# A change to a kernel

A Trainium2 kernel in raw Bass. Each change is traced through the code before it is run; then its result is given, and at the end why.

## The inputs

From the reference program:

~~~python
D_MODEL = 1024
BATCH = 1
SEQ = 1024
DEPTH = 1
D_MIX = D_MODEL
SSM_WIDTH = D_MIX // 2
SSM_GROUP = 16
SSM_GROUPS = SSM_WIDTH // SSM_GROUP
SSM_STATE = 64
MLA_HEADS = 4
QK_NOPE = 128
QK_ROPE = 64
QK_DIM = QK_NOPE + QK_ROPE
V_HEAD = 128
MLA_WIDTH = MLA_HEADS * V_HEAD
Q_LORA = 256
KV_LORA = 128
PLE_DIM = 256
ROPE_THETA = 10000.0
Q_BLOCK = 128
LN_EPS = 1e-5
RMS_EPS = 1e-6
DT_MIN = 1e-3
DT_MAX = 1e-1
MAX_POS_OFFSET = 4096
DEEPNORM_ALPHA = (2 * DEPTH) ** 0.25
DEEPNORM_BETA = (8 * DEPTH) ** -0.25
IN_SPLITS = (SSM_WIDTH, SSM_WIDTH, Q_LORA, KV_LORA, QK_ROPE, MLA_WIDTH)
D_IN = sum(IN_SPLITS)
IN_SPLIT_POINTS = tuple(int(v) for v in np.cumsum(IN_SPLITS)[:-1])
GRID_W = 64
HEAD_DIM = 64
N_HEADS_DIL = 8
N_HEADS_NA = 8
WIDTH_DIL = N_HEADS_DIL * HEAD_DIM
WIDTH_NA = N_HEADS_NA * HEAD_DIM
DIL_PATTERNS = ((128, 1), (512, 4), (2048, 16))
QUERY_BLOCK = 64
NA_ROWS_MAX = 8
NA_COLS = 16
T5_BUCKETS = 32
T5_MAX_DISTANCE = 1024
D_FF = 2816
CONV_WIDTH = 3
def setup_inputs(seed=0):
    out = dict(first_inputs(seed))
    for name, value in second_inputs(seed + 1).items():
        if name != "x":
            out[name + "_2"] = value
    return out
def setup_inputs(seed=0):
    import zlib
    import numpy as np
    out = dict(_drawn_inputs(seed))
    spreads = {}
    factors = {'a_re': 64.0,
     'a_im': 64.0,
     'log_dt': 64.0,
     'b_re': 64.0,
     'b_im': 64.0,
     'c_re': 64.0,
     'c_im': 64.0,
     'b_glu': 8.0,
     'q_norm_g': 8.0,
     'kv_norm_g': 8.0,
     'g_mix_2': 8.0,
     'g_ffn_2': 3.758,
     'conv_b_2': 8.0,
     'g_final_2': 2.704}
    for name, (base, spread) in spreads.items():
        noise = np.random.default_rng([zlib.crc32(name.encode()), seed]).standard_normal(out[name].shape)
        drawn = base * np.exp(spread * noise) if base else spread * noise
        out[name] = __import__('jax').numpy.asarray(drawn.astype(out[name].dtype))
    for name, factor in factors.items():
        out[name] = (out[name] * factor).astype(out[name].dtype)
    return out
~~~

## The kernel

This version passes the check below. Parts that the changes do not touch are left out, as marked.

~~~python
import math
from contextlib import ExitStack
import numpy as np
import concourse.bass as bass
from concourse import mybir
F32 = mybir.dt.float32
I32 = mybir.dt.int32
F32R = mybir.dt.float32r
ALU = mybir.AluOpType
ACT = mybir.ActivationFunctionType
P = 128
SEQ = 1024
D = 1024
FT = D // P
BANK = 512
PAGE = 1024
RING = 4
PAGES, FRONT = 50, 12
# ... lines 19 to 23 left out
STEP = P // GC
# ... lines 25 to 28 left out
N_UP = 22
# ... lines 30 to 35 left out
VEC = {}
# ... lines 37 to 43 left out
def program(nc, t, out):
    with ExitStack() as ctx:
        sems = {}
        def S(name):
            if name not in sems:
                sems[name] = ctx.enter_context(nc.semaphore(name))
            return sems[name]
        front = ctx.enter_context(nc.sbuf_tensor("front", [P, FRONT * PAGE], F32))
        back = ctx.enter_context(nc.sbuf_tensor("back", [P, (PAGES - FRONT) * PAGE], F32))
        pages_at = nc.sbuf_base - PAGES * PAGE * 4
        def cols(a, b, parts=P):
            if b <= FRONT * PAGE:
                return front[0:parts, a:b]
            return back[0:parts, a - FRONT * PAGE:b - FRONT * PAGE]
        def rounded_pages(name, a, n):
            return [nc.alloc_sbuf_tensor_at(f"{name}_{k}", [P, PAGE], F32R, offset=pages_at + at * PAGE * 4)[:, :]
                    for k, at in enumerate(range(a, a + n) if isinstance(a, int) else a)]
        ps = ctx.enter_context(nc.psum_tensor("ps", [P, 8, BANK], F32))
        def sb(name, cols, dt=F32):
            return ctx.enter_context(nc.sbuf_tensor(f"sb_{name}", [P, cols], dt))
        def page(a, n=1, off=0):
            return cols(a * PAGE + off, (a + n) * PAGE + off)
        def pages(a, n):
            return page(a, n).rearrange("p (k t) -> p k t", k=n)
        def two(b):
            return ps[:, b:b + 2, :].rearrange("p a b -> p (a b)")
# ... lines 70 to 90 left out
        ring = pages(0, RING)
# ... lines 92 to 135 left out
        _pt = 36 * PAGE
        NPT = [[cols(_pt + 768 * k + 384 * i, _pt + 768 * k + 384 * (i + 1)) for i in range(2)] for k in range(2)]
        NB = cols(38 * PAGE, 41 * PAGE).rearrange("p (b i v r c) -> p b i v r c", b=2, i=2, v=2, r=16)
# ... lines 139 to 146 stand in the diff
        HH, HL = rounded_pages("h_high", 4, FT), rounded_pages("h_low", 42, FT)
        WR = rounded_pages("w_parts", 34, 4)
        WR_1 = rounded_pages("w_parts_1", 36, 4)
        MH, ML = rounded_pages("mix_high", (15, 46, 48, 49, 42, 43, 44, 45), 8), \
            rounded_pages("mix_low", (16, 17, 18, 19, 24, 25, 26, 27), 8)
# ... lines 152 to 160 stand in the diff
        na_min, na_sum, na_inv = sb("na_min", 8), sb("na_sum", 8), sb("na_inv", 8)
        dist_dram = nc.dram_tensor("bias_by_distance", (HEADS2, 1024), F32, kind="Internal").ap()
        conv = vec[:, VEC["conv_w"][0]:VEC["conv_w"][0] + 8 * N_UP]
        def pg(view, m):
            return view[:, m, :] if isinstance(m, int) else \
                view[:, bass.ds(m, 1), :].rearrange("p k t -> p (k t)")
        def one(view, m):
            return view[:, m:m + 1] if isinstance(m, int) else view[:, bass.ds(m, 1)]
# ... lines 169 to 173 left out
        block = ctx.enter_context(nc.Block())
# ... lines 175 to 186 left out
        def attention_pe(pe, A, bufs, items, per_turn, turns):
            SBUF, PTB = bufs
            n, step, used = len(items), 0, 0
# ... lines 190 to 232 left out
        def attention_dve(dve, A, bufs, items, per_turn, turns, scale, before):
            SBUF, PTB = bufs
            n, step, used = len(items), 0, 0
            for what in steps_of(items, per_turn, turns):
# ... lines 237 to 239 left out
                if isinstance(what, str):
                    _, dst, times = turns[int(what)]
# ... lines 242 to 516 left out
        def na_act(act):
            for u in range(NA_UNITS + OUT_LAG):
# ... lines 519 to 538 left out
                if o >= 0 and o % 4 == 3:
                    hp, half = divmod(o // 4, 2)
# ... lines 541 to 585 left out
        def norm_pe(pe, N, kts, src, ones_, centered, T, ready=None, parts=FT):
# ... lines 587 to 617 left out
        def sum_pe(pe, N, T):
            pe.wait_ge(S("tile_added"), added_to(N, ADDED[N] - 1))
            sum_tiles(pe, 0, ones[:], T[2], True, False)
            for k in range(ADDED[N], FT):
                pe.wait_ge(S("norm_square"), squares_to(N, k + 1))
# ... lines 623 to 629 stand in the diff
            return x[:, h * BANK:(h + 1) * BANK]
# ... lines 631 to 703 left out
        def rstd_dve(dve, N, kts, src, centered, T, between=None):
# ... lines 705 to 773 left out
        B_WOUT = 39
# ... lines 775 to 780 left out
        B_WOUT2 = B_MERGE + 24
# ... lines 782 to 791 stand in the diff
                sp.dma_start(ring[:, b % RING, 0:cols], src).then_inc(S(f"w_landed{b % RING}"), 16)
            def loads(base, first, srcs):
                for j, (src, cols) in enumerate(srcs):
                    if not (isinstance(first, int) and first + j < RING):
                        sp.wait_ge(S("w_used"), first + (j - RING + 1))
                    load(base + j, None, src, cols)
            def tile_of(w, m):
                return (w[bass.ds(m, 1)].rearrange("a p n -> (a p) n"), w.shape[2])
            def w_in_blocks(i):
                out_ = []
# ... lines 802 to 808 stand in the diff
            loads(B_UKV, B_UKV, [tile_of(t["w_ukv"], 0)])
            loads(B_UQ, B_UQ, [tile_of(t["w_uq"], m) for m in range(2)])
            loads(B_GLU, B_GLU, [tile_of(t["w_glu"], m) for m in range(2)])
            loads(B_PP, B_PP, [tile_of(t["w_pp"], m) for m in range(2)])
            def slot_free(b):
# ... lines 814 to 819 stand in the diff
                    name, count = slot_free(b0 + j)
                    sp.wait_ge(S(name), count)
                    load(b0 + j, None, src, cols)
                if its > 1:
                    kinds = KINDS[b0 - B_WOUT:b0 - B_WOUT + per]
                    more = {"w_split": kinds.count("split"), "raw_used": kinds.count("raw")}
                    with sp.Fori(1, its) as i:
                        for j, (src, cols) in enumerate(srcs(i)):
                            name, count = slot_free(b0 + per + j)
                            sp.wait_ge(S(name), i * more[name] + (count - more[name]))
                            load(b0 + j, None, src, cols)
# ... lines 831 to 855 left out
            for hp in range(4):
                if hp >= 2:
                    sp.wait_ge(S("na_scores_read"), 16 * (hp - 1))
                for i in range(2):
                    for r in range(16):
                        first = min(max(r - 4, 0), 8)
# ... lines 862 to 864 left out
            stage(B_MERGE, 12, 2, lambda i: [x for j in range(4) for x in (
# ... lines 866 to 874 stand in the diff
                    sp.dma_start(out[k * P:(k + 1) * P, h * BANK:(h + 1) * BANK], half_of(X4[:, k, :], h))\
                        .then_inc(S("out_written"), 16)
            sp.wait_ge(S("out_written"), 16 * 2 * FT)
# ... lines 878 to 883 left out
        def _(pool):
# ... lines 885 to 931 left out
            for k in range(4):
# ... lines 933 to 935 left out
                pool.tensor_tensor(ML[k], GS[:, k, :], MH[k].bitcast(F32), ALU.subtract).then_inc(S("gs_split"), 1)
            pool.wait_ge(S("mla_out"), 32)
            pool.dma_start(PT_IN, t["pT"].rearrange("(k p) t -> p k t", p=P)).then_inc(S("p_landed"), 16)
# ... lines 939 to 946 stand in the diff
                parts = WR_1 if b < B_V1 else WR
                pool.tensor_tensor(parts[n % 2], raw, zero[:, 0:1].to_broadcast((P, PAGE)), ALU.add)\
                    .then_inc(S("w_high"), 1)
                pool.wait_ge(S("w_high"), i * more + (n + 1))
                pool.tensor_tensor(parts[2 + n % 2], raw, parts[n % 2].bitcast(F32),
                                   ALU.subtract).then_inc(S("w_split"), 1)
            def split_stage(b0, per, its):
                kinds = KINDS[b0 - B_WOUT:b0 - B_WOUT + per]
                for j in range(per):
                    if kinds[j] == "split":
                        split(b0 + j)
                if its > 1:
                    with pool.Fori(1, its) as i:
                        for j in range(per):
                            if kinds[j] == "split":
                                split(b0 + j, i, per)
# ... lines 963 to 985 left out
            def gate_first(u):
# ... lines 987 to 996 left out
                if u % 4 == 1:
                    ins.then_inc(S("w_high" if u < 26 else "w_split"), 1)
            na_pool(pool, lambda u: gate_first(u) if 22 <= u < 30 else None)
            pool.wait_ge(S("na_out"), NA_UNITS)
            for b in range(1, 12):
                split(B_MERGE + b)
# ... lines 1003 to 1009 stand in the diff
        def _(act):
            act.dma_start(small[:, 0:3 * PAIRS], t["ssm"][:, 0:3 * PAIRS]).then_inc(S("vec_landed"), 16)
# ... lines 1012 to 1018 stand in the diff
            act.dma_start(dsk[0:GC, :], t["dsk"]).then_inc(S("consts_landed"), 16)
# ... lines 1020 to 1031 left out
            def z(tile, dst, func):
                act.wait_ge(S("z_tile"), tile + 1)
                src = two(2 * (tile % 2))
                if tile < 4:
                    dst = dst.rearrange("p (s n) -> p n s", s=STEP)
# ... lines 1037 to 1128 left out
            def high(k, ready, count, src):
# ... lines 1130 to 1156 left out
            for what in MIX_ACT:
# ... lines 1158 to 1161 left out
                elif what == "copy":
                    act.wait_ge(S("norm_spread"), norms_to("rms_mix"))
# ... lines 1164 to 1170 stand in the diff
                    src = two(2 * (m % 2))
                    if m < 4 and A == "na":
                        act.activation(QN2[:, m, :].rearrange("p (m r c) -> p m r c", m=8, c=8), by_tile(src),
                                       ACT.Copy, scale=HD ** -0.5).then_inc(S("na_qk_free"), 1)
                    elif m < 4:
                        act.activation(DQ[:, m, :].rearrange("p (b r j) -> p b r j", b=8, r=4),
                                       src.rearrange("p (b j r) -> p b r j", b=8, r=4),
                                       ACT.Copy, scale=HD ** -0.5).then_inc(S("dil_qk_free"), 1)
                    else:
                        keys = K2 if A == "na" else DK
                        act.activation(keys[:, m - 4, :], src, ACT.Copy).then_inc(S(f"{A}_qk_free"), 1)
                ada_read(a0, 8)
# ... lines 1183 to 1189 stand in the diff
                act.wait_ge(S("na_v_tiles"), j + 1)
                act.activation(VTR[:, j, :].rearrange("p (m r c) -> p m r c", m=8, c=8), by_tile(two(2 * j)), ACT.Copy)\
# ... lines 1192 to 1197 left out
            def merge_body(i):
                for j in range(4):
                    for half in range(2):
                        act.wait_ge(S("gate_tile"), i * 8 + (2 * j + half + 1))
# ... lines 1202 to 1206 left out
            merge_body(1)
# ... lines 1208 to 1220 stand in the diff
                act.activation(HH[k], HV2[:, k, :], ACT.Identity, scale=gains[:, 8 + k:9 + k], bias=ada[:, 24 + k:25 + k])\
                    .then_inc(S("h_high"), 1)
            for k in range(FT):
# ... lines 1224 to 1260 stand in the diff
                ffn_high(kk)
# ... lines 1262 to 1266 left out
        def _(dve):
# ... lines 1268 to 1330 left out
            for m in (1, 2, 4):
                last = slice(m, m + 1)
# ... lines 1333 to 1531 left out
                dve.tensor_tensor(HL[k], H4[:, k % 4, :], HH[k].bitcast(F32), ALU.subtract).then_inc(S("h_split"), 1)
# ... lines 1533 to 1539 left out
            def low(base, src, ready=None, tiles=range(FT)):
# ... lines 1541 to 1569 left out
            def merge_body(i):
                for j in range(4):
# ... lines 1572 to 1576 left out
                    dve.tensor_tensor(a, a, two(4), ALU.mult).then_inc(S("branch_read"), 1)
                    dve.tensor_tensor(b, b, two(6), ALU.mult).then_inc(S("branch_read"), 1)
                    dve.wait_ge(S("branch_read"), i * 8 + (2 * j + 2))
                    dve.tensor_tensor(pg(MRG, i * 4 + j), a, b, ALU.add).then_inc(S("gate_used"), 1)
# ... lines 1581 to 1587 stand in the diff
                                         ALU.mult, ALU.add).then_inc(S("x3_ready"), 1)
                if m < ADDED["rms_ffn"]:
                    square_dve(dve, "rms_ffn", m, TEMPS_5)
# ... lines 1591 to 1628 stand in the diff
                                                 ALU.mult, ALU.add).then_inc(S("x4_ready"), 1)
                if N_UP + 4 <= kk < N_UP + 8:
# ... lines 1631 to 1649 left out
        def _(pe):
# ... lines 1651 to 1681 left out
            def products(bank, w_high, w_low, high, low, give_back=None, ready=None, low_ready=None, between=None,
                         step=None):
# ... lines 1684 to 1705 left out
            def tile3(bank, slot, give_back=None, waits=None, between=None, step=None):
                ready = None if waits is None else lambda k: pe.wait_ge(S("h_split"), waits + k + 1)
                return products(bank, WR[slot], WR[2 + slot], HH, HL, give_back, ready, None, between, step)
            def with_ada(tiles, base, a0, done, free, rhs, ready=None):
                for m in range(*tiles):
# ... lines 1711 to 1714 left out
                    tile(2 * (m % 2), b % RING, rhs, ready=ready if m == 0 else None, give_back=m > 0,
# ... lines 1716 to 1722 stand in the diff
                     lambda k: pe.wait_ge(S("norm_ready"), tiles_to("ln_emb", k + 1)))
# ... lines 1724 to 1794 left out
            pe.sem_inc(S("w_used"), 1)
# ... lines 1796 to 1804 left out
            pe.sem_inc(S("w_used"), 1)
# ... lines 1806 to 1815 left out
            pe.sem_inc(S("w_used"), 1)
# ... lines 1817 to 1827 left out
                    pe.sem_inc(S("w_used"), 1)
# ... lines 1829 to 1842 left out
                    pe.sem_inc(S("w_used"), 1)
# ... lines 1844 to 1912 left out
                    tile3(2 * (m % 2), n % 2, "w_used" if m else None,
                          between=(lambda: ada_column(a0 + m - 1, "raw_used")) if m else None)\
# ... lines 1915 to 1943 left out
                pe.sem_inc(S("w_used"), 1)
# ... lines 1945 to 1987 left out
            pe.sem_inc(S("w_used"), 1)
            pe.wait_ge(S("gate_free"), 16)
            def wo2_body(i):
                first = isinstance(i, int) and i == 0
# ... lines 1992 to 1997 left out
                    tile3(2 * (j % 2), n % 2, None if start else "w_used", 2 * FT if start else None)\
# ... lines 1999 to 2003 left out
            pe.sem_inc(S("w_used"), 1)
            sum_pe(pe, "rms_ffn", TEMPS_5)
            def up_first():
                for late in (False, True):
                    for m in range(2):
                        n = nth(B_UP + m)
                        pe.wait_ge(S("w_split"), n + 1)
                        for k in range(FT):
                            pe.wait_ge(S("h_split" if late else "h_high"), 3 * FT + k + 1)
                            for w_ in (0,) if late else (0, 2):
                                for nt in range(2):
                                    mm = pe.matmul(ps[:, 2 * m + nt, :], WR[n % 2 + w_][:, k * P:(k + 1) * P],
                                                   (HL if late else HH)[k][:, nt * BANK:(nt + 1) * BANK],
                                                   start=not late and k == 0 and w_ == 0, stop=late and k == FT - 1)
                                    if late and m and k == 0 and nt == 0:
                                        mm.then_inc(S("w_used"), 1)
# ... lines 2020 to 2044 stand in the diff
                for q, (w_, x_) in enumerate(((0, 0), (0, 4), (2, 0))):
# ... lines 2046 to 2051 left out
            def down_ready(kk):
                pe.wait_ge(S("w_split"), nth(B_DOWN + kk // 2) + 1)
                pe.wait_ge(S("ffn_split"), kk + 1)
# ... lines 2055 to 2061 stand in the diff
                    mm = down(kk, m, (0, 1))
# ... lines 2063 to 2077 left out
def kernel(**inputs):
# ... lines 2079 to 2087 left out
    def cols(v):
        return v.reshape(-1, P).T
# ... lines 2090 to 2104 left out
    p_ = _np.arange(P)
# ... lines 2106 to 2153 left out
        "w_up": tiled(alternate(g["w_up_2"][0][:, :N_UP * P], g["w_up_2"][0][:, N_UP * P:])),
# ... lines 2155 to 2167 left out
~~~

## The check

Each version is built for the chip and then run in the instruction-level simulator with its race detector on. The run must end, and the outputs must be finite and agree with the reference within bounds. A version can fail by a data race, a semaphore race, a deadlock, NaN or inf, wrong values, a read of memory that it has not written, or a refusal by the build. The simulator fills memory that was never written with NaN and refuses most reads of bytes that still belong to an earlier tile.

## Change 1, to the kernel above

~~~diff
--- before.py
+++ after.py
@@ -139,8 +139,11 @@
         COLM = cols(41 * PAGE, 41 * PAGE + 24)
         VTR = pages(16, 4)
         MRG, GT = pages(20, FT), pages(38, 2)
-        ACTV, UPB = pages(12, N_UP), pages(38, 4)
-        TEMPS_4 = (page(38), page(39), page(40))
+        ACTV, UPB, UPC = pages(20, 6), pages(38, 2), pages(18, 2)
+        ACT_BACK = [42, 43, 44, 45, 46, 47, 48, 49, 28, 29, 30, 31, 26, 27, 18, 19]
+        BACK_GROUPS = ((0, 4), (4, 4), (8, 4), (12, 2), (14, 2))
+        U2_, P1_, U3_, S2_ = (cols(26 * PAGE + BANK * k, 26 * PAGE + BANK * (k + 1)) for k in range(4))
+        TEMPS_4 = (page(38), page(39), page(16))
         TEMPS_5 = (page(28), page(29), page(30))
         HV, HV2, H4 = pages(24, FT), pages(20, FT), pages(16, 4)
         X3, X4 = pages(12, FT), pages(4, FT)
@@ -152,9 +155,22 @@
         UH, UL = rounded_pages("u_high", (12, 13, 14, 20, 21, 22, 23, 40), 8), \
             rounded_pages("u_low", (16, 17, 18, 19, 24, 25, 26, 27), 8)
         GATE_FIRST = rounded_pages("gate_first", 20, 2)
-        AR = rounded_pages("ffn_parts", 42, 8)
+        AR = rounded_pages("ffn_parts", (32, 33, 40, 41, 12, 13, 14, 15), 8)
+        WR_UP = rounded_pages("up_parts", (16, 17, 34, 36, 35, 37), 6)
+        def rounded(name, a, n):
+            return nc.alloc_sbuf_tensor_at(name, [P, n * PAGE], F32R, offset=pages_at + a * PAGE * 4)[:, :]
+        def quarter(view, k, t):
+            return view[:, 4 * k:4 * k + 4, t * BANK:(t + 1) * BANK]
+        def of_half(x):
+            return x.rearrange("p (k t) -> p k t", k=4)
+        T_SUM = [of_half(page(a, 2)) for a in (30, 40, 14)]
+        T_HIGH = [of_half(rounded(f"t_high{i}", a, 2)) for i, a in enumerate((28, 32, 12))] + \
+            [quarter(rounded("t_high3", 4, 4).rearrange("p (k t) -> p k t", k=4), 0, 1)]
+        T_LOW = [of_half(rounded(f"t_low{i}", a, 2)) for i, a in enumerate((30, 40, 14))] + \
+            [quarter(rounded("t_low3", 42, 4).rearrange("p (k t) -> p k t", k=4), 0, 1)]
         BH = rounded_pages("branch_high", (12, 13, 14, 15, 32, 33, 40, 41), 8)
         BL = rounded_pages("branch_low", (28, 29, 30, 31, 16, 17, 18, 19), 8)
+        act_spill = nc.dram_tensor("activations", (16, P, SEQ), F32, kind="Internal").ap()
         x_spill = nc.dram_tensor("residual", (D, SEQ), F32, kind="Internal").ap()\
             .rearrange("(k p) t -> p k t", p=P)
         relb, gains, zero = sb("relb", 8), sb("gains", 16), sb("zero", 1)
@@ -623,7 +639,7 @@
                 sum_tiles(pe, 0, ones[:], T[k % 2], False, k == FT - 1).then_inc(S("norm_square_used"), 1)
             pe.wait_ge(S("norm_rstd"), norms_to(N))
             spread_tiles(pe, T[2][:, 256:512]).then_inc(S("norm_spread"), 1)
-        FINAL_SUM, FINAL_STD = (0, 6), page(41)
+        FINAL_SUM, FINAL_STD = (0, 6), page(17)
         FINAL_SPREAD = (ps[:, 2:4, 0:256], ps[:, 4:6, 0:256])
         FINAL_SQUARES = [page(38 + m // 2)[:, m % 2 * BANK:m % 2 * BANK + BANK] for m in range(4)]
         def half_of(x, h):
@@ -782,10 +798,45 @@
         B_UP = B_WOUT2 + 8
         B_DOWN = B_UP + 2 * N_UP
         KINDS = ["split", "raw"] * 16 + (["split"] * 4 + ["split", "raw"] * 8) * 2 + \
-            ["split"] * (24 + 8 + 2 * N_UP + N_UP)
+            ["split"] * (24 + 8 + 4) + ["summed"] * (2 * N_UP - 4) + ["split"] * N_UP
         assert len(KINDS) == B_DOWN + N_UP - B_WOUT
+        FIRST = 2
+        UP_ORDER = []
+        for n_ in range(FIRST, N_UP):
+            UP_ORDER += [(n_, p_) for p_ in (1, 6, 2, 7, 5, 4)]
+            if n_ > FIRST:
+                UP_ORDER.insert(-5, (n_ - 1, 3))
+        UP_ORDER.append((N_UP - 1, 3))
+        UP_AT = {x: i for i, x in enumerate(UP_ORDER)}
+        N_PARTS = len(UP_ORDER)
         def nth(b):
-            return KINDS[:b - B_WOUT].count(KINDS[b - B_WOUT])
+            return KINDS[:b - B_WOUT].count(KINDS[b - B_WOUT]) + (N_PARTS if b >= B_DOWN else 0)
+        SPLIT_UP = nth(B_UP + 2 * FIRST - 1) + 1
+        def multiplied(n, p):
+            return 2 * FIRST + UP_AT[n, p] + 1
+        dve_order = [("t", 1), ("t", 2), ("t", 4), ("t", 3), ("left_v", 0), ("right_v", 0), ("left_g", 0), ("right_g", 0),
+                     ("s1", 2), ("left_v", 1), ("right_v", 1), ("s4", 2), ("left_g", 1), ("right_g", 1), ("c11", 2),
+                     ("s1", 3), ("c22", 2)]
+        act_order = [("v", 0), ("g", 0), ("gelu", 0), ("v", 1), ("p1", 2), ("g", 1), ("u2", 2), ("gelu", 1), ("u3", 2)]
+        for n_ in range(FIRST + 1, N_UP + 1):
+            dve_order += [("s4", n_)] * (n_ < N_UP) + [("left_g", n_ - 1), ("right_g", n_ - 1), ("c12", n_ - 1)] + \
+                [("left_v", n_ - 1), ("right_v", n_ - 1)] + [("c11", n_), ("s1", n_ + 1), ("c22", n_)]
+            act_order += [("c21", n_ - 1), ("g", n_ - 1)] + [("p1", n_)] * (n_ < N_UP) + \
+                [("gelu", n_ - 1), ("v", n_ - 1), ("u2", n_), ("u3", n_)]
+        dve_order.remove(("s1", N_UP))
+        UP_DVE = {x: i + 1 for i, x in enumerate(dve_order)}
+        UP_ACT = {x: i + 1 for i, x in enumerate(act_order)}
+        def centred_up(n, h):
+            return UP_ACT["vg"[h], n]
+        def up_weights(n, p):
+            value, gate = (ring[:, (B_UP + 2 * n + j) % RING, :] for j in range(2))
+            return {1: value[:, 0:BANK], 7: value[:, 0:BANK], 2: value[:, BANK:], 3: value[:, BANK:],
+                    5: gate[:, 0:BANK], 4: gate[:, BANK:], 6: S2_}[p]
+        def up_bank(n):
+            return 4 * (n % 2)
+        def act_at(kk):
+            at = kk % N_UP
+            return ACTV[:, (16 + at) % 6, :] if at < 6 else page(ACT_BACK[at - 6])
         @block.sync
         def _(sp):
             def load(b, q, src, cols=PAGE):
@@ -802,7 +853,7 @@
                 for j in range(4):
                     out_ += [tile_of(t["w_in"], i * 4 + j), tile_of(t["w_ada"], i * 4 + j)]
                 return out_
-            sp.wait_ge(S("x_landed3"), 16)
+            sp.wait_ge(S("landed3"), 16)
             loads(0, 0, w_in_blocks(0))
             with sp.Fori(1, 4) as i:
                 loads(0, i * 8, w_in_blocks(i))
@@ -814,6 +865,9 @@
                 o = b - RING
                 if o < B_WOUT:
                     return "w_used", o + 1
+                if KINDS[o - B_WOUT] == "summed":
+                    n, half = divmod(o - B_UP, 2)
+                    return "w_split", SPLIT_UP + UP_AT[n, 4 if half else 3] + 1
                 return ("w_split" if KINDS[o - B_WOUT] == "split" else "raw_used"), nth(o) + 1
             def stage(b0, per, its, srcs):
                 for j, (src, cols) in enumerate(srcs(0)):
@@ -866,9 +920,16 @@
                 tile_of(t["w_gates"], i * 8 + 2 * j), tile_of(t["w_gates"], i * 8 + (2 * j + 1)),
                 tile_of(t["w_branch"], i * 4 + j))])
             stage(B_WOUT2, 4, 2, lambda i: [tile_of(t["w_out_2"], i * 4 + j) for j in range(4)])
-            stage(B_UP, 4, N_UP // 2, lambda i: [tile_of(t["w_up"], i * 4 + j) for j in range(4)])
-            stage(B_DOWN, 4, 5, lambda i: [tile_of(t["w_down"], i * 4 + j) for j in range(4)])
-            stage(B_DOWN + 20, 2, 1, lambda i: [tile_of(t["w_down"], 20 + j) for j in range(2)])
+            stage(B_UP, 4, 1, lambda i: [tile_of(t["w_up"], j) for j in range(4)])
+            for n in range(FIRST, N_UP):
+                stage(B_UP + 2 * n, 2, 1, lambda i: [tile_of(t["w_up"], 2 * n + j) for j in range(2)])
+                if 4 <= n < 20:
+                    sp.wait_ge(S("ffn_ready"), n - 3)
+                    sp.wait_ge(S("spilled"), 32 + 16 * (n - 4))
+                    sp.dma_start(act_spill[n - 4], ACTV[:, (n - 4) % 6, :]).then_inc(S("spilled"), 16)
+            for b in range(N_UP):
+                at = b // 11 * 11 + (b % 11 + 8) % 11
+                stage(B_DOWN + b, 1, 1, lambda i: [tile_of(t["w_down"], at)])
             for h in range(2):
                 for k in range(FT):
                     sp.wait_ge(S("norm_ready"), tiles_to("final", 8 * h + k + 1))
@@ -939,8 +1000,10 @@
             def split(b, i=0, per=0):
                 n, more = nth(b), KINDS[b - B_WOUT:b - B_WOUT + per].count("split")
                 pool.wait_ge(S(f"w_landed{b % RING}"), i * (16 * per // RING) + 16 * (b // RING + 1))
-                if (n >= 2 or per) and b < B_DOWN + 2:
+                if (n >= 2 or per) and b < B_DOWN:
                     pool.wait_ge(S("w_used"), i * more + (B_WOUT + n - 1))
+                elif B_DOWN <= b < B_DOWN + 2:
+                    pool.wait_ge(S("up_tile"), 2 * FIRST + N_PARTS - 4 + 2 * (b - B_DOWN))
                 elif b >= B_DOWN + 2:
                     pool.wait_ge(S("down_used"), 2 * (b - B_DOWN) - 2)
                 raw = ring[:, b % RING, :]
@@ -1003,7 +1066,22 @@
             for b in range(12):
                 split(B_MERGE + 12 + b)
             split_stage(B_WOUT2, 4, 2)
-            split_stage(B_UP, 4, N_UP // 2)
+            for b in range(4):
+                split(B_UP + b)
+            for s, (n, p) in enumerate(UP_ORDER):
+                parts, src = WR_UP[s % 6], up_weights(n, p)
+                pool.wait_ge(S("w_high"), SPLIT_UP + s + 1)
+                pool.tensor_tensor(parts[:, BANK:], src, parts[:, 0:BANK].bitcast(F32), ALU.subtract)\
+                    .then_inc(S("w_split"), 1)
+                if p == 1:
+                    a11, a21, a22 = up_weights(n, 1), up_weights(n, 5), up_weights(n, 4)
+                    gate = B_UP + 2 * n + 1
+                    pool.wait_ge(S(f"w_landed{gate % RING}"), 16 * (gate // RING + 1))
+                    pool.wait_ge(S("w_split"), SPLIT_UP + s + 1)
+                    pool.tensor_tensor(a11, a11, a21, ALU.subtract).then_inc(S("up_sum"), 1)
+                    pool.wait_ge(S("up_sum"), 2 * (n - FIRST) + 1)
+                    pool.wait_ge(S("up_dve"), UP_DVE["s4", n - 1] if n > FIRST else UP_DVE["t", 3])
+                    pool.tensor_tensor(S2_, a22, a11, ALU.subtract).then_inc(S("up_sum"), 1)
             for b in range(B_DOWN, B_DOWN + N_UP):
                 split(b)
         @block.scalar
@@ -1012,7 +1090,7 @@
             act.dma_start(vec[:], t["vec"]).then_inc(S("vec_landed"), 16)
             for h in range(4):
                 act.dma_start(XN[:, 2 * h:2 * h + 2, :], t["xT"].rearrange("(k p) t -> p k t", p=P)
-                              [:, 2 * h:2 * h + 2, :]).then_inc(S(f"x_landed{h}"), 16)
+                              [:, 2 * h:2 * h + 2, :]).then_inc(S(f"landed{h}"), 16)
             act.dma_start(ident[:], t["ident"]).then_inc(S("consts_landed"), 16)
             act.dma_start(BC, t["ssm"][:, 3 * PAIRS:].rearrange("p (i q c) -> p i q c", i=4, q=PAIRS))\
                 .then_inc(S("consts_landed"), 16)
@@ -1164,7 +1242,7 @@
                     act.activation(quarters(RSTD_MIX), ps[:, 0:4, 0:256], ACT.Copy).then_inc(S("norm_stat_read"), 1)
                 else:
                     (biased if what[0] == "y" else mixed_high)(what[1])
-            act.dma_start(x_spill, HV).then_inc(S("x2_spilled"), 16)
+            act.dma_start(x_spill, HV).then_inc(S("spilled"), 16)
             def qk_tiles(A, a0):
                 for m in range(8):
                     act.wait_ge(S(f"{A}_qk_tile"), m + 1)
@@ -1183,7 +1261,7 @@
             for j in range(2):
                 act.wait_ge(S("dil_v_tiles"), j + 1)
                 act.activation(DVT[:, j, :], two(2 * j), ACT.Copy).then_inc(S("dil_v_act"), 1)
-            act.wait_ge(S("x2_spilled"), 16)
+            act.wait_ge(S("spilled"), 16)
             qk_tiles("dil", 32)
             dl_act(act)
             for j in range(2):
@@ -1208,13 +1286,13 @@
             for k in range(FT - 1):
                 high(k, "gate_used", k + 1, MRG)
             act.wait_ge(S("branch_tile"), 8)
-            act.dma_start(X3, x_spill).then_inc(S("x2_back"), 16)
+            act.dma_start(X3, x_spill).then_inc(S("back"), 16)
             high(FT - 1, "gate_used", FT, MRG)
             act.wait_ge(S("gains_made"), 2)
             for k in range(FT):
                 act.wait_ge(S("x3_ready"), k + 1)
                 square_act(act, "rms_ffn", k, lambda k: X3[:, k, :], TEMPS_5)
-            act.dma_start(x_spill, X3).then_inc(S("x3_spilled"), 16)
+            act.dma_start(x_spill, X3).then_inc(S("spilled"), 16)
             root_act(act, "rms_ffn", TEMPS_5, 1)
             for k in range(FT):
                 act.wait_ge(S("norm_scaled"), tiles_to("rms_ffn", k + 1))
@@ -1224,37 +1302,112 @@
                 act.activation(HV2[:, k, :], HV2[:, k, :], ACT.Identity, scale=gains[:, 8 + k:9 + k],
                                bias=ada[:, 24 + k:25 + k]).then_inc(S("norm_ready"), 1)
             def ffn_high(kk):
-                if kk < N_UP:
-                    act.wait_ge(S("ffn_ready"), kk + 1)
+                if kk < 6:
+                    act.wait_ge(S("ffn_ready"), 16 + kk + 1)
+                elif kk < N_UP:
+                    act.wait_ge(S(f"landed{min((kk - 6) // 4, 3)}"), 32 if kk < 18 else 48)
                 if kk >= 4:
                     act.wait_ge(S("down_used"), kk - 3)
-                act.activation(AR[kk % 4], ACTV[:, kk % N_UP, :], ACT.Copy).then_inc(S("ffn_high"), 1)
-            def up_body(i):
-                for j in range(2):
-                    for half in range(2):
-                        last = isinstance(i, int) and 4 * i + 2 * j + half == 2 * N_UP - 1
-                        if last:
-                            act.wait_ge(S("up_tile"), 2 * N_UP)
-                            ffn_high(0)
-                            ffn_high(1)
-                        act.wait_ge(S("up_tile"), 2 * N_UP + 1 if last else i * 4 + (2 * j + half + 1))
-                        if not (isinstance(i, int) and i == 0):
-                            act.wait_ge(S("ffn_ready"), i * 2 + (j - 1))
-                        n = i * 2 + j
-                        act.activation(UPB[:, 2 * j + half, :], two(4 * j + 2 * half), ACT.Identity,
-                                       scale=one(conv, n + (2 + half) * N_UP),
-                                       bias=one(conv, n + (6 + half) * N_UP)).then_inc(S("up_centre"), 1)
-                    act.wait_ge(S("up_taps"), i * 4 + (2 * j + 2))
-                    act.activation(UPB[:, 2 * j + 1, :], UPB[:, 2 * j + 1, :], ACT.Gelu_apprx_tanh)\
-                        .then_inc(S("up_gelu"), 1)
-            up_body(0)
-            with act.Fori(1, N_UP // 2 - 1) as i:
-                up_body(i)
-            up_body(N_UP // 2 - 1)
-            act.wait_ge(S("up_tile"), 2 * N_UP + 1)
-            act.dma_start(X4, x_spill).then_inc(S("x3_back"), 16)
+                act.activation(AR[kk % 4], act_at(kk), ACT.Copy).then_inc(S("ffn_high"), 1)
+            def t_high(i):
+                act.wait_ge(S("up_dve"), UP_DVE["t", i])
+                src = T_SUM[i - 1] if i < 4 else quarter(HV2, 1, 0)
+                act.activation(T_HIGH[i - 1], src, ACT.Copy).then_inc(S("h_high"), 1)
+            def part_high(s):
+                n, p = UP_ORDER[s]
+                if s >= 6:
+                    act.wait_ge(S("up_tile"), 2 * FIRST + s - 5)
+                elif s >= 2:
+                    act.wait_ge(S("up_tile"), 3 if s < 4 else 4)
+                block = B_UP + 2 * n + (p == 4)
+                if p in (1, 2, 4):
+                    act.wait_ge(S(f"w_landed{block % RING}"), 16 * (block // RING + 1))
+                elif p in (6, 7):
+                    act.wait_ge(S("up_sum"), 2 * (n - FIRST) + (1 if p == 7 else 2))
+                else:
+                    act.wait_ge(S("up_dve"), UP_DVE["s4" if p == 3 else "s1", n])
+                act.activation(WR_UP[s % 6][:, 0:BANK], up_weights(n, p), ACT.Copy).then_inc(S("w_high"), 1)
+            def centre(n, half, src):
+                if n > 0:
+                    act.wait_ge(S("ffn_ready"), n)
+                act.activation(UPB[:, half, :], src, ACT.Identity, scale=one(conv, n + (2 + half) * N_UP),
+                               bias=one(conv, n + (6 + half) * N_UP)).then_inc(S("up_act"), 1)
+            def gelu(n):
+                act.wait_ge(S("up_dve"), UP_DVE["right_g", n])
+                act.activation(UPB[:, 1, :], UPB[:, 1, :], ACT.Gelu_apprx_tanh).then_inc(S("up_act"), 1)
+            def partial(n, p, dst, before):
+                act.wait_ge(S("up_tile"), multiplied(n, p))
+                if before:
+                    act.wait_ge(S("up_dve"), before)
+                act.activation(dst, ps[:, up_bank(n), :], ACT.Copy).then_inc(S("up_act"), 1)
+            def gate_centre(n):
+                act.wait_ge(S("up_act"), UP_ACT["c21", n])
+                act.wait_ge(S("up_dve"), UP_DVE["c22", n])
+                centre(n, 1, UPC[:, 1, :])
+            def value_centre(n):
+                act.wait_ge(S("up_dve"), UP_DVE["c12", n])
+                centre(n, 0, UPC[:, 0, :])
+            t_high(1)
+            for half in range(2):
+                act.wait_ge(S("up_tile"), half + 1)
+                centre(0, half, two(2 * half))
+            t_high(2)
+            act.wait_ge(S("spilled"), 32)
+            act.wait_ge(S("w_split"), SPLIT_UP)
+            part_high(0)
+            t_high(3)
+            part_high(1)
+            gelu(0)
+            part_high(2)
+            part_high(3)
+            act.wait_ge(S("up_tile"), 3)
+            centre(1, 0, two(4))
+            part_high(4)
+            part_high(5)
+            for s in range(1, N_PARTS + 1):
+                n, p = UP_ORDER[s - 1]
+                if p == 1:
+                    partial(n, 1, P1_, UP_DVE["c11", n - 1] if n > FIRST else None)
+                elif p == 6:
+                    if n == FIRST:
+                        act.wait_ge(S("h_split"), 4 * FT + 4)
+                    partial(n, 6, U2_, UP_DVE["c12", n - 1] if n > FIRST else None)
+                elif p == 7:
+                    partial(n, 7, U3_, UP_DVE["c22", n - 1] if n > FIRST else None)
+                elif p == 4:
+                    partial(n, 4, UPC[:, 1, 0:BANK], UP_DVE["right_g", n - 1] if n > FIRST else None)
+                    if s + 5 < N_PARTS:
+                        part_high(s + 5)
+                    gate_centre(n)
+                    continue
+                if s + 5 < N_PARTS:
+                    part_high(s + 5)
+                if n == FIRST:
+                    if p == 1:
+                        t_high(4)
+                        act.wait_ge(S("up_tile"), 4)
+                        centre(1, 1, two(6))
+                    elif p == 6:
+                        gelu(1)
+                elif p == 1:
+                    gelu(n - 1)
+                elif p == 3 and n < N_UP - 1:
+                    value_centre(n)
+                if n == N_UP - 1 and p in (7, 5):
+                    act.wait_ge(S("up_tile"), multiplied(n, 6))
+                    for kk in range(2):
+                        ffn_high(kk + (2 if p == 5 else 0))
+            gelu(N_UP - 1)
+            value_centre(N_UP - 1)
+            act.wait_ge(S("up_tile"), 2 * FIRST + N_PARTS)
+            act.wait_ge(S("spilled"), 32 + 16 * 16)
+            for g, (first, n) in enumerate(BACK_GROUPS):
+                if g == 3:
+                    act.dma_start(X4, x_spill).then_inc(S("back"), 16)
+                    act.wait_ge(S("up_dve"), UP_DVE["right_v", N_UP - 1])
+                act.dma_start(pages(ACT_BACK[first], n), act_spill[first:first + n].rearrange("k p t -> p k t"))                    .then_inc(S(f"landed{min(g, 3)}"), 16)
             act.activation(stat[:, 0:1], eps[:, 1:2], ACT.Sqrt)
-            for kk in range(2, 2 * N_UP):
+            for kk in range(4, 2 * N_UP):
                 if N_UP + 3 <= kk < N_UP + 7:
                     act.wait_ge(S("x4_ready"), kk - N_UP - 2)
                     square_act(act, "final", kk - N_UP - 3, lambda k: X4[:, k, :], TEMPS_4)
@@ -1581,7 +1734,7 @@
             merge_body(0)
             merge_body(1)
             low(2 * FT, lambda k: MRG[:, k, :], tiles=(FT - 1,))
-            dve.wait_ge(S("x2_back"), 16)
+            dve.wait_ge(S("back"), 16)
             for m in range(FT):
                 dve.wait_ge(S("wo2_tile"), m + 1)
                 dve.scalar_tensor_tensor(X3[:, m, :], two(2 * (m % 2)), ada[:, 16 + m:17 + m], X3[:, m, :],
@@ -1591,38 +1744,88 @@
             dve.wait_ge(S("x3_ready"), 8)
             norm_dve(dve, "rms_ffn", FT, lambda k: X3[:, k, :], lambda k: HV2[:, k, :], False, TEMPS_5)
             low(3 * FT, lambda k: HV2[:, k, :], lambda k: dve.wait_ge(S("norm_ready"), tiles_to("rms_ffn", k + 1)))
-            dve.wait_ge(S("x3_spilled"), 16)
+            def t_sum(i, dst, a, b):
+                dve.tensor_tensor(dst, a, b, ALU.subtract).then_inc(S("up_dve"), 1)
+                dve.wait_ge(S("up_dve"), UP_DVE["t", i])
+            def t_low(i):
+                dve.wait_ge(S("h_high"), 4 * FT + i)
+                dve.tensor_tensor(T_LOW[i - 1], T_SUM[i - 1] if i < 4 else quarter(HV2, 1, 0),
+                                  T_HIGH[i - 1].bitcast(F32), ALU.subtract).then_inc(S("h_split"), 1)
+            def sum_1(n):
+                a21, a22 = up_weights(n, 5), up_weights(n, 4)
+                dve.wait_ge(S("up_sum"), 2 * (n - FIRST) + 1)
+                dve.tensor_tensor(a21, a21, a22, ALU.add).then_inc(S("up_dve"), 1)
+            def sum_4(n):
+                a12 = up_weights(n, 2)
+                dve.wait_ge(S("w_split"), SPLIT_UP + UP_AT[n, 2] + 1)
+                dve.wait_ge(S("up_sum"), 2 * (n - FIRST) + 2)
+                dve.tensor_tensor(a12, a12, S2_, ALU.subtract).then_inc(S("up_dve"), 1)
+            def taps(n, half, src):
+                y = UPB[:, half, :]
+                dve.wait_ge(S("up_act"), centred_up(n, half))
+                dve.scalar_tensor_tensor(y[:, 1:], src[:, :SEQ - 1], one(conv, n + (half * N_UP)), y[:, 1:],
+                                         ALU.mult, ALU.add).then_inc(S("up_dve"), 1)
+                dve.wait_ge(S("up_dve"), UP_DVE["left_" + "vg"[half], n])
+                dve.scalar_tensor_tensor(y[:, :SEQ - 1], src[:, 1:], one(conv, n + ((4 + half) * N_UP)),
+                                         y[:, :SEQ - 1], ALU.mult, ALU.add).then_inc(S("up_dve"), 1)
+            def activated(n):
+                dve.wait_ge(S("up_act"), UP_ACT["gelu", n])
+                dve.wait_ge(S("up_dve"), UP_DVE["right_v" if n else "right_g", n])
+                if n >= 6:
+                    dve.wait_ge(S("spilled"), 32 + 16 * (n - 5))
+                dve.tensor_tensor(ACTV[:, n % 6, :], UPB[:, 0, :], UPB[:, 1, :], ALU.mult).then_inc(S("ffn_ready"), 1)
+            def c_sum(n, p, half, t, part, given):
+                dve.wait_ge(S("up_tile"), multiplied(n, p))
+                dve.wait_ge(S("up_act"), UP_ACT[given, n])
+                dve.tensor_tensor(UPC[:, half, t * BANK:(t + 1) * BANK], ps[:, up_bank(n) + (1 if p == 2 else 2), :],
+                                  part, ALU.add).then_inc(S("up_dve"), 1)
             def ffn_low(kk):
                 dve.wait_ge(S("ffn_high"), kk + 1)
-                dve.tensor_tensor(AR[4 + kk % 4], ACTV[:, kk % N_UP, :],
-                                  AR[kk % 4].bitcast(F32), ALU.subtract).then_inc(S("ffn_split"), 1)
-            def up_body(i):
-                for j in range(2):
-                    n = i * 2 + j
-                    for half in range(2):
-                        if isinstance(i, int) and 2 * n + half == 2 * N_UP - 1:
-                            ffn_low(0)
-                            ffn_low(1)
-                        y, src = UPB[:, 2 * j + half, :], two(4 * j + 2 * half)
-                        dve.wait_ge(S("up_centre"), i * 4 + (2 * j + half + 1))
-                        dve.scalar_tensor_tensor(y[:, 1:], src[:, :SEQ - 1],
-                                                 one(conv, n + (half * N_UP)), y[:, 1:],
-                                                 ALU.mult, ALU.add).then_inc(S("up_left"), 1)
-                        dve.wait_ge(S("up_left"), i * 4 + (2 * j + half + 1))
-                        dve.scalar_tensor_tensor(y[:, :SEQ - 1], src[:, 1:],
-                                                 one(conv, n + ((4 + half) * N_UP)), y[:, :SEQ - 1],
-                                                 ALU.mult, ALU.add).then_inc(S("up_taps"), 1)
-                    dve.wait_ge(S("up_gelu"), i * 2 + (j + 1))
-                    dve.tensor_tensor(pg(ACTV, n), UPB[:, 2 * j, :], UPB[:, 2 * j + 1, :], ALU.mult)\
-                        .then_inc(S("ffn_ready"), 1)
-            with dve.Fori(0, N_UP // 2 - 1) as i:
-                up_body(i)
-            up_body(N_UP // 2 - 1)
-            dve.wait_ge(S("ffn_ready"), N_UP)
-            for kk in range(2, 2 * N_UP):
+                dve.tensor_tensor(AR[4 + kk % 4], act_at(kk), AR[kk % 4].bitcast(F32), ALU.subtract)\
+                    .then_inc(S("ffn_split"), 1)
+            t_sum(1, T_SUM[0], quarter(HV2, 0, 1), quarter(HV2, 0, 0))
+            t_sum(2, T_SUM[1], quarter(HV2, 1, 1), T_SUM[0])
+            t_sum(4, quarter(HV2, 1, 0), quarter(HV2, 1, 0), T_SUM[1])
+            dve.wait_ge(S("spilled"), 32)
+            t_sum(3, T_SUM[2], quarter(HV2, 1, 1), quarter(HV2, 0, 1))
+            for half in range(2):
+                taps(0, half, two(2 * half))
+            activated(0)
+            sum_1(FIRST)
+            for i in range(1, 4):
+                t_low(i)
+            taps(1, 0, two(4))
+            sum_4(FIRST)
+            t_low(4)
+            taps(1, 1, two(6))
+            activated(1)
+            c_sum(FIRST, 2, 0, 0, P1_, "p1")
+            sum_1(FIRST + 1)
+            c_sum(FIRST, 5, 1, 1, U3_, "u3")
+            for n in range(FIRST + 1, N_UP):
+                sum_4(n)
+                taps(n - 1, 1, UPC[:, 1, :])
+                c_sum(n - 1, 3, 0, 1, U2_, "u2")
+                taps(n - 1, 0, UPC[:, 0, :])
+                activated(n - 1)
+                c_sum(n, 2, 0, 0, P1_, "p1")
+                if n + 1 < N_UP:
+                    sum_1(n + 1)
+                else:
+                    dve.wait_ge(S("up_tile"), multiplied(n, 7))
+                    ffn_low(0)
+                    ffn_low(1)
+                c_sum(n, 5, 1, 1, U3_, "u3")
+            ffn_low(2)
+            ffn_low(3)
+            taps(N_UP - 1, 1, UPC[:, 1, :])
+            c_sum(N_UP - 1, 3, 0, 1, U2_, "u2")
+            taps(N_UP - 1, 0, UPC[:, 0, :])
+            activated(N_UP - 1)
+            for kk in range(4, 2 * N_UP):
                 if kk == N_UP + 1:
                     dve.wait_ge(S("down_used"), N_UP)
-                    dve.wait_ge(S("x3_back"), 16)
+                    dve.wait_ge(S("back"), 32)
                     for j in range(4):
                         x = X4[:, j, :]
                         dve.scalar_tensor_tensor(x, two(2 * j), ada[:, 40 + j:41 + j], x,
@@ -1716,7 +1919,7 @@
                          between=(lambda: ada_column(a0 + m - 1, "w_used")) if m else None).then_inc(S(done), 1)
             pe.wait_ge(S("ones_set"), 1)
             norm_pe(pe, "ln_emb", FT, lambda k: XN[:, k, :], ones[:], True, TEMPS_1,
-                    lambda k: pe.wait_ge(S(f"x_landed{k // 2}"), 16))
+                    lambda k: pe.wait_ge(S(f"landed{k // 2}"), 16))
             pe.wait_ge(S("act_step"), ACT_STEP["c_ready"])
             xn = lambda k: XN[:, k, :]
             with_ada((0, 8), 0, 0, "z_tile", "z_free", xn,
@@ -2020,25 +2223,41 @@
                         if late:
                             mm.then_inc(S("up_tile"), 1)
                 pe.wait_ge(S("norm_scaled"), tiles_to("rms_ffn", FT))
-            def up_body(i):
-                first = isinstance(i, int) and i == 0
-                if first:
-                    up_first()
-                for j in range(1 if first else 0, 2):
-                    for half in range(2):
-                        n = nth(B_UP + 2 * j + half)
-                        pe.wait_ge(S("w_split"), i * 4 + (n + 1))
-                        if not first:
-                            pe.wait_ge(S("up_taps"), i * 4 + (2 * j + half - 3))
-                        last = isinstance(i, int) and 4 * i + 2 * j + half == 2 * N_UP - 1
-                        tile3(4 * j + 2 * half, n % 2, "w_used", step="up_tile" if last else None)\
-                            .then_inc(S("up_tile"), 1)
-            up_body(0)
-            with pe.Fori(1, N_UP // 2 - 1) as i:
-                up_body(i)
-            up_body(N_UP // 2 - 1)
-            pe.wait_ge(S("up_tile"), 2 * N_UP + 1)
-            pe.sem_inc(S("w_used"), 1)
+            up_first()
+            for half in range(2):
+                n = nth(B_UP + 2 + half)
+                pe.wait_ge(S("w_split"), n + 1)
+                tile3(4 + 2 * half, n % 2, "w_used").then_inc(S("up_tile"), 1)
+            def up_input(p, k):
+                if p < 4:
+                    t = slice(BANK, PAGE) if p == 3 else slice(0, BANK)
+                    return [x[k if p == 1 else 4 + k][:, t] for x in (HH, HL)]
+                i = 3 if p == 4 else p - 5
+                return T_HIGH[i][:, k, :], T_LOW[i][:, k, :]
+            for s, (n, p) in enumerate(UP_ORDER):
+                pe.wait_ge(S("w_split"), SPLIT_UP + s + 1)
+                if n == FIRST and p >= 4:
+                    pe.wait_ge(S("h_split"), 4 * FT + (4 if p == 4 else p - 4))
+                if p == 1:
+                    if n < FIRST + 2:
+                        pe.wait_ge(S("up_dve"), UP_DVE["right_g", n - 2])
+                    else:
+                        pe.wait_ge(S("up_act"), UP_ACT["c21", n - 2])
+                elif p in (2, 5):
+                    if n >= FIRST + 2:
+                        pe.wait_ge(S("up_dve"), UP_DVE["c11" if p == 2 else "c12", n - 2])
+                elif p == 3:
+                    pe.wait_ge(S("up_dve"), UP_DVE["c22", n])
+                else:
+                    pe.wait_ge(S("up_act"), UP_ACT[{6: "p1", 7: "u2", 4: "u3"}[p], n])
+                o = ps[:, up_bank(n) + (1 if p == 2 else 2 if p in (3, 5) else 0), :]
+                parts = WR_UP[s % 6]
+                for k in range(4):
+                    high, low = up_input(p, k)
+                    for q, (at, x) in enumerate(((0, high), (0, low), (BANK, high))):
+                        mm = pe.matmul(o, parts[:, at + k * P:at + (k + 1) * P], x,
+                                       start=p in (1, 2, 5) and k == 0 and q == 0, stop=k == 3 and q == 2, skip_group_check=True)
+                mm.then_inc(S("up_tile"), 1)
             order = [(0, (0, 1)), (1, (0, 1)), (0, (2, 3)), (1, (2, 3))] + [(kk, range(4)) for kk in range(2, 2 * N_UP - 4)]
             def down(kk, m, halves):
                 k, n = kk % N_UP, nth(B_DOWN + kk // 2)
@@ -2055,7 +2274,9 @@
             for at_, (kk, ms) in enumerate(order):
                 down_ready(kk)
                 if at_ in (0, 2):
-                    pe.wait_ge(S("up_taps"), 2 * N_UP - 2 + at_)
+                    last = N_UP - 2 + at_ // 2
+                    pe.wait_ge(S("up_act"), UP_ACT["c21", last])
+                    pe.wait_ge(S("up_dve"), UP_DVE["c12", last])
                 for m in ms:
                     if kk == N_UP:
                         pe.wait_ge(S("x4_ready"), m + 1)
~~~

### Trace

1. Hunks in order.
   - Pages: ACTV is 20-25, UPB 38-39, UPC 18-19, U2_/P1_/U3_/S2_ are halves of pages 26-27, and AR, WR_UP, T_SUM, T_HIGH, T_LOW, TEMPS_4[2] and FINAL_STD are placed anew.
   - Tables: UP_ORDER, UP_DVE, UP_ACT, `nth`, `slot_free`.
   - sync: up loads per n, sixteen activation spills, reordered w_down.
   - gpsimd: low parts and S3/S2 sums.
   - scalar: high parts, centres, partials, read-back DMAs.
   - vector: T sums, S1/S4, C sums, taps.
   - tensor: seven half products per n.
   - Semaphores renamed to landed, spilled, back; up_act, up_dve, up_sum are new.

2. Algebra. With a11, a12 the value halves and a21, a22 the gate halves, gpsimd makes S3 = a11-a21 and S2 = a22-S3. Vector makes S1 = a21+a22 and S4 = a12-S2. The inputs are T1 = b12-b11, T2 = b22-T1, T3 = b22-b12, and `t_sum(4, ...)` gives b21-T2, the negated T4. Bank 0 accumulates p1, +p6 (U2), +p7 (U3), +p4 (C21, where the negated T4 gives the right sign). Bank 1 holds p2, and C11 = P1+p2. Bank 2 holds p5, C22 = U3+p5, then +p3, and C12 = U2+p5+p3. These are the Winograd identities. `up_input` picks T_HIGH[p-5] for 5, 6, 7 and [3] for p4, which match. `start=p in (1,2,5)` opens each bank once, so later products add on set bits.

3. UP_ORDER. n=2 gives 1,6,2,7,5,4. For n=3, `insert(-5, (2,3))` lands between (3,1) and (3,6). The total is 140. With b the index of (n,1), the rest is (n-1,3)=b+1, 6=b+2, 2=b+3, 7=b+4, 5=b+5, 4=b+6. `multiplied(2,1)` = 5, after two increments from `up_first` and two tiles.

4. Do the tick tables match the emission? Vector emits t1,t2,t4,t3, taps 0, s1(2), taps(1,0), s4(2), taps(1,1), c11, s1(3), c22, then per n s4, g taps, c12, v taps, c11, s1(n+1), c22. The table is the same, with ("s1",22) removed. Scalar emits v0,g0,gelu0,v1,p1(2),g1,u2,gelu1,u3, then c21(2),g2,p1(3),gelu2,v2,u2(3),u3(3). At the end it emits c21, g, gelu, v for 21, which the table gives. The entries past the end are never waited on.

5. w_high and w_split. Split blocks before B_UP number 16+24+24+8 = 72, so SPLIT_UP = 76. Could scalar's increments of w_high mix with gpsimd's? Scalar waits `w_split` >= 76 before `part_high(0)`, and gpsimd waits 76+s+1 for each part. At B_DOWN nth = 216 and w_high stands at 216. The counts agree.

6. Part buffers. s%6 maps to pages 16,17,34,36,35,37. The third full tile (n=74) uses 34/36 and the fourth 35/37. Parts 2,3 wait up_tile 3 and parts 4,5 wait 4. From s=6 the wait is s-1, which is product s-6 finished. At the tail, pages 34/36 are last used by s=134/135, finished at up_tile 140, and 35/37 by 136/137 at 142. The split waits are exactly 140 and 142.

7. Is a ring half overwritten before its last reader? a11 becomes S3 after gpsimd waits its own w_split for p1. a21 becomes S1 after up_sum 2(n-2)+1. a12 becomes S4 after w_split of (n,2). S2_ is rewritten after s4(n-1), and gpsimd has already made that n-1's p6 low part. `slot_free` returns w_split of (n,3) for a value block and (n,4) for a gate block, which are the last reads. Closed.

8. Overlays. T_SUM[0] on 30-31 follows the norm. T_SUM[2] on 14-15 lies in X3, and vector waits spilled 32 first. WR_UP on 16-17 has the same wait on scalar. T_HIGH[3] overwrites HH[0..3] columns 512-1023. Scalar runs `t_high(4)` after up_tile 5, so all full tiles are finished, and later products read only columns 0-511 of HH[0..3]. T_LOW[3] follows through h_high 36. U2_ covers part of the T4 sum in HV2, and scalar waits h_split 36. P1_ follows `t_high(3)`, hence t3. S2_ waits t3 on gpsimd. All are ordered.

9. PSUM. (2,1) waits right_g of 0 and (3,1) right_g of 1, which free banks 0-3 and 4-7. Later p1 waits c21(n-2), p2 waits c11(n-2), p5 waits c12(n-2), and p3 waits c22(n). p6, p7, p4 wait p1, u2, u3. The down order waits c21 and c12 of 20 for banks 0-3, then of 21 for banks 4-7. No bank has two engines in it. The Trainium skill page "PSUM — Partial Sum Buffer" makes any two engines on one bank and quadrant an error, so these waits carry the design.

10. UPC and partials. C21 waits right_g(n-1). C11 and C12 follow the value taps of n-1 on vector, which waited for the centre. P1_, U2_, U3_ wait c11, c12, c22 of n-1. The gate centre waits c21 and c22, the value centre c12. UPB is refilled after ffn_ready n. Closed.

11. Deadlock at the start: scalar's w_split 76 needs gpsimd's fourth split, which needs w_used from the third tile, which has no `up_dve` wait. `part_high(4)` needs s1(2), after activated(0) and gelu(0), already issued. Vector's `t_low(4)` needs scalar past product (2,1), which needs right_g(0), earlier on vector. In a middle trip, `part_high((n,3))` is reached while handling (n,6). s4(n) then needs c22(n-1) and w_split(n,2), both from parts already issued. `part_high((n,5))` at (n-1,4) precedes gate_centre(n-1) and needs s1(n), which stands before c22(n-1). No cycle.

12. Spills. sync at n=4 waits ffn_ready 1 and spilled 32. At n=19 it spills activation 15 and reaches 288. Vector's activated(6) waits 48, spill 0. Each spill waits for the previous full count; the skill page "DMA: Bandwidth & Descriptors" warns that two DMAs in flight on one semaphore can fill each other's count. landed3 takes two DMAs at once, but its reader waits for the full 48. `back` goes 16 then 32, and the second DMA is issued long after vector's first wait.

13. Read-back. down position 0 loads block 8 (activations 16,17), then 9, 10, 0... `act_at(0)` is ACTV[4], where activation 16 went, and position 6 is spill 0. Pages 42-49 and 28-31 are refilled after up_tile 144, and 26-27 and 18-19 also after right_v(21). Early AR: pages 32,33,40,41 wait product (21,6), and 12-15 wait (21,7). X4 on 4-11 follows up_tile 144. TEMPS_4[2] and FINAL_STD on pages 16-17 come after product 140.

14. Legality. Gpsimd touches SBUF only, C sums have one PSUM input, and F32R operands are written through F32R views. Leftover uses of old semaphore names in omitted lines cannot be checked.

15. No fault is found. The riskiest access is T_HIGH[3] written over live HH pages, closed by scalar's wait for `multiplied(2,1)` = 5 before `t_high(4)`. The forecast is a pass, with remaining doubt in omitted final-norm lines.

Verdict before the run: it passes the check (chance of passing: 86 in 100).

### Result

The version deadlocked.

~~~text
DeadlockException: Deadlock detected!
simulate(): machine quiescent with 45 timeline(s) still parked — deadlock:
  core 0 I-15006: parked on SemWait { wait: SyncWait { sync_type: semaphore, id: 221, ant_name: Some("up_act"), wait_mode: sem_ge_imm, wait_value: Some(15), wait_reg: None }, receive_overhead_ns: 29 }
  core 0 I-15024:
~~~

## Trying a fix

The message shows a wait for `up_act` to reach 15, and is cut after I-15024. `UP_ACT` numbers ("v", 2) as 14 and ("u2", 3) as 15, so the wait is for the U2 partial of n = 3, which tensor's product (3, 7) needs. Scalar's loop emits 13 with `gelu(2)` and then handles (2, 3). There `if n == FIRST:` is true, its inner tests know only p = 1 and p = 6, and `elif p == 3 and n < N_UP - 1:` hangs on the outer test. `value_centre(2)` is therefore never issued. The partial (3, 6) raises the count only to 14, (3, 7) stays parked, and scalar then waits for that product. The added `elif` set this off. A repair must emit the centre at (2, 3) too, in the table's place. Making the branch its own `if` does that. Dropping v2 from the table would leave the value half uncentred.

~~~diff
--- before.py
+++ after.py
@@ -1392,5 +1392,5 @@
                 elif p == 1:
                     gelu(n - 1)
-                elif p == 3 and n < N_UP - 1:
+                if p == 3 and n < N_UP - 1:
                     value_centre(n)
                 if n == N_UP - 1 and p in (7, 5):
~~~

Scalar now emits v2 as 14 and U2 of n = 3 as 15, so table and emission agree to the end. The new centre waits for c12 of 2, whose product (2, 3) and U2 precede it, and for `ffn_ready` 2, already given, so no cycle arises. For n = 21 the condition still leaves the centre to the tail. The risk is a fault that the early stop hid: overlays, the read-back, or likely something in the left-out norm lines. Chance of passing: 86 in 100.

The patched version passed the check.

The run confirms that one `value_centre(2)` in its place lets the kernel end with agreeing values and no reported race; the patched version was not run on a chip. The patch cures the fault. It adds no wait beyond those that the change wrote into `value_centre`, and gives up neither an overlap nor a part of the change. The printed chain shows no second entry lost this way: for n = FIRST, p 1 and 6 have their own tests, and the rest need no call.

## Why change 1 failed

The deciding rule is in the kernel's code: a wait taken from `UP_ACT` stands for its own entry only if scalar's branches emit the entries of `act_order` up to that one, each once and in that order. Before the change `up_body` issued both centres of every n without a condition on the entry, and the waits were computed from the same i, j and half, so no table could drift from the emission. The missing increment would hang a chip as well (not run).

The trace in hindsight. Step 4 failed. It lists "v2" among the ticks that scalar emits, but that list repeats `act_order` and does not match the loop. Running the printed chain for the entry (2,3) would have shown it.

Step 11's "No cycle" checked the weight parts and never the p7 wait `UP_ACT["u2", n]` against scalar's real count. Step 10's "the value centre c12" took the call as present for n = 2, so its close of the UPB and UPC accesses does not hold there: the wait of vector's `taps(2, 0, ...)` for 14 is met by the increment of `partial(3, 6, ...)`, with no centre made. In the patched version that wait meets its own centre. Step 15's pass rested on these. The other counts recheck: 140 parts, SPLIT_UP 76, 216 at B_DOWN, spilled 288.

To carry over. When waits take their values from a table of emission order, walk the emitting loop's branches for every kind of index, the first and the last included, and count the increments actually emitted against the table. A special case such as `n == FIRST` can shadow a later `elif`.
